# Moving the deferred shift block of the adaLN modulation one k-tile later in the first projection phase

A Trainium2 kernel in raw Bass, reviewed for correctness before it was run.

## The reference

~~~python
import math
import jax, jax.numpy as jnp
from jax import lax
import numpy as np
D_MODEL = 2048
BATCH = 1
SEQ = 512
DEPTH = 1
CTX_LEN = 256
GRID_W = 64
EPS = 1e-6
MIX_W = D_MODEL
HY_W = D_MODEL // 4
MLA_HEADS = 8
MLA_DN = 128
MLA_DR = 64
MLA_DV = 128
MLA_W = MLA_HEADS * MLA_DV
Q_RANK = D_MODEL // 4
KV_RANK = D_MODEL // 8
POOL_W = D_MODEL // 4
POOL_WINDOWS = (2, 4, 8, 16)
N_POOL_GROUPS = len(POOL_WINDOWS)
POOL_GROUP = POOL_W // N_POOL_GROUPS
SHORT_CONV = 3
FILTER_EMB = 33
FILTER_BANDS = (FILTER_EMB - 1) // 2
FILTER_HIDDEN = 64
DECAY_TARGET = 1e-2
FAST_DECAY = 0.3
SLOW_DECAY = 1.5
ROPE_BASE = 10000.0
Q_BLOCK = 128
ATTN_SCALE = (MLA_DN + MLA_DR) ** -0.5
OFF_HY = 0
OFF_HY_G = OFF_HY + 3 * HY_W
OFF_Q = OFF_HY_G + HY_W
OFF_KV = OFF_Q + Q_RANK
OFF_KR = OFF_KV + KV_RANK
OFF_MLA_G = OFF_KR + MLA_DR
OFF_POOL = OFF_MLA_G + MLA_W
OFF_POOL_G = OFF_POOL + POOL_W
N_IN = OFF_POOL_G + POOL_W
kernel_name = "hybrid_hyena_mla_pool_prefix_dit"
def rmsnorm(x, g):
    xf = x.astype(jnp.float32)
    y = xf * lax.rsqrt(jnp.mean(xf * xf, axis=-1, keepdims=True) + EPS)
    return (y * g.astype(jnp.float32)).astype(x.dtype)
def adaln(cond, w_ada, b_ada):
    mod = jax.nn.silu(cond) @ w_ada + b_ada
    shift, scale, gate = jnp.split(mod[:, None, :], 3, axis=-1)
    return shift, scale, gate
def rope_tables(L):
    n_rows = L // GRID_W
    row = jnp.broadcast_to(jnp.arange(n_rows, dtype=jnp.float32)[:, None], (n_rows, GRID_W)).reshape(L)
    col = jnp.broadcast_to(jnp.arange(GRID_W, dtype=jnp.float32)[None, :], (n_rows, GRID_W)).reshape(L)
    n_freq = MLA_DR // 4
    inv = ROPE_BASE ** (-jnp.arange(n_freq, dtype=jnp.float32) / n_freq)
    ang = jnp.concatenate([row[:, None] * inv, col[:, None] * inv], axis=-1)
    return jnp.cos(ang), jnp.sin(ang)
def apply_rope(x, cos, sin):
    xf = x.astype(jnp.float32).reshape(*x.shape[:-1], -1, 2)
    x0, x1 = xf[..., 0], xf[..., 1]
    out = jnp.stack([x0 * cos - x1 * sin, x0 * sin + x1 * cos], axis=-1)
    return out.reshape(x.shape).astype(x.dtype)
def short_conv(u, w, b):
    L = u.shape[1]
    up = jnp.pad(u, ((0, 0), (1, 1), (0, 0)))
    return up[:, :L] * w[0] + up[:, 1:L + 1] * w[1] + up[:, 2:] * w[2] + b
def hyena_spectrum(L, w1, b1, freq, w2, b2, w3):
    f32 = jnp.float32
    t = jnp.linspace(0.0, 1.0, L, dtype=f32)[:, None]
    wpos = (2.0 * math.pi / L) * jnp.arange(L, dtype=f32)[:, None]
    bands = jnp.linspace(1e-4, FILTER_BANDS - 1, FILTER_BANDS, dtype=f32)[None, :]
    feats = jnp.concatenate([t, jnp.cos(bands * wpos), -jnp.sin(bands * wpos)], axis=-1)
    h = jnp.sin(freq * (feats @ w1 + b1))
    h = jnp.sin(freq * (h @ w2 + b2))
    h = (h @ w3).astype(f32).reshape(L, 2, 2, HY_W)
    deltas = jnp.abs(jnp.linspace(math.log(DECAY_TARGET) / SLOW_DECAY,
                                  math.log(DECAY_TARGET) / FAST_DECAY, HY_W, dtype=f32))
    h = h * jnp.exp(-t[:, :, None, None] * deltas)
    k = jnp.concatenate([h[:, :, 0], jnp.zeros_like(h[:1, :, 0]), h[:0:-1, :, 1]], axis=0)
    k = k * lax.rsqrt(jnp.sum(k * k, axis=0, keepdims=True) + EPS)
    return jnp.fft.rfft(k, axis=0)
def fft_long_conv(z, k_f, bias):
    L = z.shape[1]
    zf = z.astype(jnp.float32)
    y = jnp.fft.irfft(jnp.fft.rfft(zf, n=2 * L, axis=1) * k_f, n=2 * L, axis=1)[:, :L]
    return (y + zf * bias.astype(jnp.float32)).astype(z.dtype)
def hyena_mix(u, lp):
    L = u.shape[1]
    u = short_conv(u, lp["hy_conv_w"], lp["hy_conv_b"])
    v, x1, x2 = jnp.split(u, 3, axis=-1)
    k_f = hyena_spectrum(L, lp["hf_w1"], lp["hf_b1"], lp["hf_freq"], lp["hf_w2"], lp["hf_b2"], lp["hf_w3"])
    z = x1 * fft_long_conv(v, k_f[:, 0], lp["hy_bias"][0])
    return x2 * fft_long_conv(z, k_f[:, 1], lp["hy_bias"][1])
def mla_queries(u_q, q_norm_g, w_uq, rope):
    B, L, _ = u_q.shape
    q = (rmsnorm(u_q, q_norm_g) @ w_uq).reshape(B, L, MLA_HEADS, MLA_DN + MLA_DR)
    q_nope, q_rope = q[..., :MLA_DN], q[..., MLA_DN:]
    if rope is not None:
        q_rope = apply_rope(q_rope, rope[0][:, None, :], rope[1][:, None, :])
    return q_nope, q_rope
def mla_keys(u_kvr, kv_norm_g, w_ukv, rope):
    B, L, _ = u_kvr.shape
    kv = (rmsnorm(u_kvr[..., :KV_RANK], kv_norm_g) @ w_ukv).reshape(B, L, MLA_HEADS, MLA_DN + MLA_DV)
    k_rope = u_kvr[..., KV_RANK:]
    if rope is not None:
        k_rope = apply_rope(k_rope, rope[0], rope[1])
    return kv[..., :MLA_DN], k_rope, kv[..., MLA_DN:]
def attend(q_nope, q_rope, k_nope, k_rope, v):
    s = (jnp.einsum('bqhd,bkhd->bhqk', q_nope, k_nope)
         + jnp.einsum('bqhr,bkr->bhqk', q_rope, k_rope))
    p = jax.nn.softmax(s.astype(jnp.float32) * ATTN_SCALE, axis=-1).astype(v.dtype)
    return jnp.einsum('bhqk,bkhd->bqhd', p, v)
def blocked_attend(q_nope, q_rope, k_nope, k_rope, v):
    B, L, H, _ = q_nope.shape
    nb = L // Q_BLOCK
    qn = q_nope.reshape(B, nb, Q_BLOCK, H, MLA_DN).swapaxes(0, 1)
    qr = q_rope.reshape(B, nb, Q_BLOCK, H, MLA_DR).swapaxes(0, 1)
    o = lax.map(lambda qb: attend(qb[0], qb[1], k_nope, k_rope, v), (qn, qr))
    return o.swapaxes(0, 1).reshape(B, L, H * MLA_DV)
def pool_mix(u, w_pool, pool_scale):
    B, L, _ = u.shape
    uf = u.astype(jnp.float32).reshape(B, L, N_POOL_GROUPS, POOL_GROUP)
    cs = jnp.pad(jnp.cumsum(uf, axis=1), ((0, 0), (1, 0), (0, 0), (0, 0)))
    t = jnp.arange(L)[:, None]
    halves = jnp.asarray(np.array([w // 2 for w in POOL_WINDOWS], dtype=np.int32))[None, :]
    lo = jnp.clip(t - halves, 0, L)
    hi = jnp.clip(t + halves, 0, L)
    gid = jnp.arange(N_POOL_GROUPS)[None, :]
    mean = (cs[:, hi, gid] - cs[:, lo, gid]) / (hi - lo).astype(jnp.float32)[None, :, :, None]
    d = (mean - uf).astype(u.dtype)
    y = jnp.einsum('blgc,gcd->blgd', d, w_pool).reshape(B, L, POOL_W)
    return y * pool_scale
def mixer(u, keys, lp, rope, blocked):
    B, L, _ = u.shape
    hy = hyena_mix(u[..., OFF_HY:OFF_HY_G], lp) * jax.nn.silu(u[..., OFF_HY_G:OFF_Q])
    q_nope, q_rope = mla_queries(u[..., OFF_Q:OFF_KV], lp["q_norm_g"], lp["w_uq"], rope)
    if blocked:
        att = blocked_attend(q_nope, q_rope, *keys)
    else:
        att = attend(q_nope, q_rope, *keys).reshape(B, L, MLA_W)
    mla = att * jax.nn.silu(u[..., OFF_MLA_G:OFF_POOL])
    pool = pool_mix(u[..., OFF_POOL:OFF_POOL_G], lp["w_pool"], lp["pool_scale"]) * jax.nn.silu(u[..., OFF_POOL_G:])
    return jnp.concatenate([hy, mla, pool], axis=-1)
def setup_inputs(seed: int = 0) -> dict:
    key = jax.random.key(seed)
    ks = jax.random.split(key, 25)
    def nrm(k, shape, scale):
        return jax.random.normal(k, shape, jnp.float32) * scale
    return {
        "x": nrm(ks[0], (BATCH, SEQ, D_MODEL), 1.0),
        "c": nrm(ks[1], (BATCH, D_MODEL), 1.0),
        "ctx": nrm(ks[2], (BATCH, CTX_LEN, D_MODEL), 1.0),
        "c_ctx": nrm(ks[3], (D_MODEL,), 1.0),
        "norm_g": 1.0 + nrm(ks[4], (DEPTH, D_MODEL), 0.02),
        "w_ada": nrm(ks[5], (DEPTH, D_MODEL, 3 * D_MODEL), 0.5 * D_MODEL ** -0.5),
        "b_ada": nrm(ks[6], (DEPTH, 3 * D_MODEL), 0.02),
        "w_in": nrm(ks[7], (DEPTH, D_MODEL, N_IN), D_MODEL ** -0.5),
        "hy_conv_w": nrm(ks[8], (DEPTH, SHORT_CONV, 3 * HY_W), SHORT_CONV ** -0.5),
        "hy_conv_b": nrm(ks[9], (DEPTH, 3 * HY_W), 0.02),
        "hf_w1": nrm(ks[10], (DEPTH, FILTER_EMB, FILTER_HIDDEN), FILTER_EMB ** -0.5),
        "hf_b1": nrm(ks[11], (DEPTH, FILTER_HIDDEN), 0.02),
        "hf_freq": 1.0 + nrm(ks[12], (DEPTH, FILTER_HIDDEN), 0.02),
        "hf_w2": nrm(ks[13], (DEPTH, FILTER_HIDDEN, FILTER_HIDDEN), FILTER_HIDDEN ** -0.5),
        "hf_b2": nrm(ks[14], (DEPTH, FILTER_HIDDEN), 0.02),
        "hf_w3": nrm(ks[15], (DEPTH, FILTER_HIDDEN, 4 * HY_W), FILTER_HIDDEN ** -0.5),
        "hy_bias": nrm(ks[16], (DEPTH, 2, HY_W), 0.1),
        "q_norm_g": 1.0 + nrm(ks[17], (DEPTH, Q_RANK), 0.02),
        "w_uq": nrm(ks[18], (DEPTH, Q_RANK, MLA_HEADS * (MLA_DN + MLA_DR)), Q_RANK ** -0.5),
        "kv_norm_g": 1.0 + nrm(ks[19], (DEPTH, KV_RANK), 0.02),
        "w_ukv": nrm(ks[20], (DEPTH, KV_RANK, MLA_HEADS * (MLA_DN + MLA_DV)), KV_RANK ** -0.5),
        "w_pool": nrm(ks[21], (DEPTH, N_POOL_GROUPS, POOL_GROUP, POOL_GROUP), POOL_GROUP ** -0.5),
        "pool_scale": 1.0 + nrm(ks[22], (DEPTH, POOL_W), 0.1),
        "w_out": nrm(ks[23], (DEPTH, MIX_W, D_MODEL), MIX_W ** -0.5),
        "final_norm_g": 1.0 + nrm(ks[24], (D_MODEL,), 0.02),
    }
def reference(x, c, ctx, c_ctx, norm_g, w_ada, b_ada, w_in, hy_conv_w, hy_conv_b,
              hf_w1, hf_b1, hf_freq, hf_w2, hf_b2, hf_w3, hy_bias,
              q_norm_g, w_uq, kv_norm_g, w_ukv, w_pool, pool_scale, w_out, final_norm_g):
    rope = rope_tables(x.shape[1])
    x_l, x_c = x, ctx
    for l in range(DEPTH):
        last = l == DEPTH - 1
        lp = {"hy_conv_w": hy_conv_w[l], "hy_conv_b": hy_conv_b[l],
              "hf_w1": hf_w1[l], "hf_b1": hf_b1[l], "hf_freq": hf_freq[l],
              "hf_w2": hf_w2[l], "hf_b2": hf_b2[l], "hf_w3": hf_w3[l], "hy_bias": hy_bias[l],
              "q_norm_g": q_norm_g[l], "w_uq": w_uq[l],
              "w_pool": w_pool[l], "pool_scale": pool_scale[l]}
        sh, sc, gt = adaln(c, w_ada[l], b_ada[l])
        sh_c, sc_c, gt_c = adaln(c_ctx[None], w_ada[l], b_ada[l])
        h_l = rmsnorm(x_l, norm_g[l]) * (1.0 + sc) + sh
        h_c = rmsnorm(x_c, norm_g[l]) * (1.0 + sc_c) + sh_c
        u_l = h_l @ w_in[l]
        if last:
            u_c = h_c @ w_in[l][:, OFF_KV:OFF_MLA_G]
            u_c_kvr = u_c
        else:
            u_c = h_c @ w_in[l]
            u_c_kvr = u_c[..., OFF_KV:OFF_MLA_G]
        k_c = mla_keys(u_c_kvr, kv_norm_g[l], w_ukv[l], None)
        k_l = mla_keys(u_l[..., OFF_KV:OFF_MLA_G], kv_norm_g[l], w_ukv[l], rope)
        keys_all = (jnp.concatenate([k_l[0], k_c[0]], axis=1),
                    jnp.concatenate([k_l[1], k_c[1]], axis=1),
                    jnp.concatenate([k_l[2], k_c[2]], axis=1))
        out_l = mixer(u_l, keys_all, lp, rope, True)
        if not last:
            out_c = mixer(u_c, k_c, lp, None, False)
            x_c = x_c + gt_c * (out_c @ w_out[l])
        x_l = x_l + gt * (out_l @ w_out[l])
    return rmsnorm(x_l, final_norm_g)
_drawn_inputs = setup_inputs
def setup_inputs(seed=0):
    import zlib
    import numpy as np
    out = dict(_drawn_inputs(seed))
    spreads = {}
    factors = {'ctx': 8.0,
     'c_ctx': 4.641,
     'norm_g': 6.443,
     'hy_conv_b': 10.438,
     'hf_b1': 3.376,
     'hf_freq': 8.0,
     'hf_b2': 2.73,
     'q_norm_g': 52.717,
     'w_uq': 5.115,
     'kv_norm_g': 64.0,
     'pool_scale': 23.463,
     'final_norm_g': 8.164}
    for name, (base, spread) in spreads.items():
        noise = np.random.default_rng([zlib.crc32(name.encode()), seed]).standard_normal(out[name].shape)
        drawn = base * np.exp(spread * noise) if base else spread * noise
        out[name] = __import__('jax').numpy.asarray(drawn.astype(out[name].dtype))
    for name, factor in factors.items():
        out[name] = (out[name] * factor).astype(out[name].dtype)
    return out
~~~

## The kernel before

This version passed the check below.

Parts that the change does not touch are left out, as marked.

~~~python
import math
from contextlib import ExitStack
import numpy as np
import concourse.bass as bass
from concourse import mybir
F32 = mybir.dt.float32
F32R = mybir.dt.float32r
ALU = mybir.AluOpType
ACT = mybir.ActivationFunctionType
AX = mybir.AxisListType
P = 128
D = 2048
KT = D // P
L = 512
LC = 256
LK = L + LC
EPS = 1e-6
HEADS, DN, DR, DV = 8, 128, 64, 128
SCALE = (DN + DR) ** -0.5
HF = L // 2
P_BSH, P_BSC, P_NG = 0, 16, 32
P_CW, P_CB, P_HB, P_QG, P_KG, P_PS = 48, 84, 96, 104, 108, 110
N_PAR = 114
T_POOL, T_Q = 13, 17
U_KV = 21 * L
U_COLS = U_KV + 3 * LK
A_TILES = 5
B_GROUPS = 17
CH = 4
KW = 3
TF, TC = (4, 20), (9, 25)
NEIGHBOURS = (2, 2, 8, 8, 10, 10, 18, 19, 26, 26, 30, 34)
GATES = 39
INVERSE, UNTURNED = (6, 9), (7, 10)
X_STEPS = (0, 2, 4, 5, 7, 8, 9, 10)
EARLY, LATE = 2, 12
def block_of(k):
    return k + (k >= LATE)
def shifts_of(k):
    return (k + 1 if k >= LATE else LATE - 1 + k if k < EARLY else k - 1)
MAGIC = 1.5 * 2.0 ** 23
TWO_PI = (6.28125, 0.0019340515136719, 1.2556659e-06)
PI_MAX = 3.1415925
def backbone(nc, mem, t, out):
    U, UG, at = mem["U"], mem["UG"], mem["at"]
    ident, ones, eps = mem["ident"], mem["ones"], mem["eps"]
    with ExitStack() as ctx:
        def alloc(name, cols, dt=F32):
            return ctx.enter_context(nc.sbuf_tensor(name, [P, cols], dt))
        def sem(name):
            return ctx.enter_context(nc.semaphore(name))
        first_in, silu_c = alloc("first_in", 2 * KT + 131 + N_PAR + 2), alloc("silu_c", 2 * KT)
        cond, hf = first_in[:, 0:2 * KT], first_in[:, 2 * KT:2 * KT + 131]
        par, comb = first_in[:, 2 * KT + 131:2 * KT + 131 + N_PAR], first_in[:, 2 * KT + 131 + N_PAR:]
        mod, scale_bias = alloc("mod", 4 * KT), alloc("scale_bias", KT)
        nrm, small, shift_cols = alloc("nrm", 8), alloc("hy_small", 8), alloc("shift_cols", 8)
        psum = ctx.enter_context(nc.psum_tensor("pp", [P, 8, 512], F32))
        ps = [psum[:, i, :] for i in range(8)]
        AW = A_TILES * P
        FREE = 43.75
        h_hi, h_lo = at("h_hi", FREE, KT * L, F32R), at("h_lo", FREE + 16, KT * L, F32R)
        wb_hi = at("w_hi", FREE + 32, 2 * 1024, F32R)
        wb_raw, wb_lo = at("w_raw", FREE + 36, KW * 1024), at("w_lo", FREE + 36, KW * 1024, F32R)
        TAB, TMP = FREE + 42, FREE + 54
        c_in_place, tmp, rstd, rstd_c = at("c_raw", TAB, KT * LC), at("h_tmp", TAB + 8, 2 * LK), at("rstd", TAB + 11, L), at("rstd_c", TMP, LC)
        a_hi, a_lo = at("a_hi", FREE + 14, 2 * L, F32R), at("a_lo", FREE + 30, 2 * L, F32R)
        spread = at("silu_spread", FREE + 13, 32 * KT)
        shift_x, shift_c = at("shift_x", TMP + 0.5, AW), at("shift_c", TMP + 1.75, 3 * P)
        rows = at("mod_rows", TMP + 2.5, 256)
        ada = [at(f"ada_raw{s}", p, 4096) for s, p in enumerate((16, 24, FREE + 32))]
        wa_raw_ = at("wa_raw", 32, 2 * AW)
        wa_first = at("wa_first", FREE + 25, EARLY * AW)
        c_hi, c_lo = at("hc_hi", 34.5, 2 * LC, F32R), at("hc_lo", 35.5, 2 * LC, F32R)
        wa_hi, wa_lo = at("wa_hi", 36.5, 2 * AW, F32R), at("wa_lo", 39, 2 * AW, F32R)
        fwd_hi, fwd_raw, fwd_lo = at("fwd_hi", TAB, 1536, F32R), at("fwd_raw", TAB + 4, 1536), at("fwd_lo", TAB + 4, 1536, F32R)
        inv_hi, inv_raw, inv_lo = at("inv_hi", TAB + 3, L, F32R), at("inv_raw", TAB + 7, L), at("inv_lo", TAB + 7, L, F32R)
        by_time = [at(f"y_by_time{x}", p, L) for x, p in enumerate((TAB + 8, TAB + 10))]
        last_hi, last_raw, last_lo = at("last_hi", 42.75, 256, F32R), at("last_raw", 43.25, 256), at("last_lo", 43.25, 256, F32R)
        T = at("temps", TMP, 5 * L)
        K = at("spectrum", 8, 8 * L)
        Z = at("z_spec", 24, 4 * L)
        h2 = at("filter_hidden", 28, L, F32R)
        steps_ = at("filter_steps", FREE, 4 * L)
        feats, arg, turns = steps_[0:33, 0:L], steps_[0:64, L:2 * L], steps_[0:64, 3 * L:4 * L]
        sines = (steps_[0:64, 2 * L:3 * L], at("filter_sine", 42.75, L)[0:64, :])
        tap_hi, tap_lo = at("tap_hi", 29, 4 * L, F32R), at("tap_lo", 33, 4 * L, F32R)
        g_hi, g_lo = at("g_hi", 29, 4 * L, F32R), at("g_lo", 33, 4 * L, F32R)
        w3_raw, w3_lo, w3_hi = at("w3_raw", 0, 2 * L), at("w3_lo", 0, 2 * L, F32R), at("w3_hi", 2, 2 * L, F32R)
        zt_hi, zt_lo = at("zt_hi", 0, 2 * L, F32R), at("zt_lo", 2, 2 * L, F32R)
        gate_raw, gate_acc = at("w_gate_raw", TAB, 4096), at("gate_acc", TAB + 8, 2048)
        gate_hi, gate_lo = at("gate_hi", TAB, 2048, F32R), at("gate_lo", TAB + 8, 2048, F32R)
        head_raw, wh_lo_, wh_hi_ = at("wh_raw", FREE, 2560), at("wh_lo", FREE + 5, 2560, F32R), at("wh_hi", FREE + 16, 2560, F32R)
        q_hi, q_lo = at("q_hi", FREE + 10, 2 * L, F32R), at("q_lo", FREE + 12, 2 * L, F32R)
        qr = at("q_rope", FREE + 14, 2 * L, F32R)
        k_hi, k_lo = at("k_hi", FREE + 21, 2 * LK, F32R), at("k_lo", FREE + 24, 2 * LK, F32R)
        v_hi, v_lo = at("v_hi", FREE + 27, 6 * 256, F32R), at("v_lo", FREE + 30, 6 * 256, F32R)
        pt_hi, pt_lo = at("pt_hi", FREE + 33, 6 * L, F32R), at("pt_lo", TAB + 10, 6 * L, F32R)
        qn_hi, qn_lo = at("qn_hi", TAB, 4 * L, F32R), at("qn_lo", 16 + T_Q, 4 * L, F32R)
        kv_hi, kv_lo = at("kv_hi", TAB + 4, 2 * LK, F32R), at("kv_lo", 37, 2 * LK, F32R)
        kr_hi, kr_lo = at("kr_hi", TAB + 7, LK, F32R), (at("kr_lo0", 40, LK, F32R), at("kr_lo1", TAB + 8.5, LK, F32R))
        wp, edge, st = at("w_pool", TMP + 4, 4 * P), at("edge", 24.75, 64), at("softmax_stats", 24.875, 16)
        m_lo = at("m_lo", 0, KT * L, F32R)
        m_hi = [at(f"m_hi{k}", p, L, F32R) for k, p in enumerate(
            [TAB + i for i in range(7)] + [FREE + 39, FREE + 40, FREE + 41, FREE + 20, FREE + 9] + [16 + T_Q + i for i in range(4)])]
        wo_places = (FREE, FREE + 5, FREE + 10)
        wo_raw = [at(f"wo_raw{i}", p, 2048) for i, p in enumerate(wo_places)]
        wo_low_ = [at(f"wo_lo{i}", p, 2048, F32R) for i, p in enumerate(wo_places)]
        wo_high_ = [at("wo_hi0", 19, 2048, F32R), at("wo_hi1", FREE + 16, 2048, F32R)]
        gate_rows_, gain, y_out = at("gate_rows", 25, D), at("gain", TAB + 10, D), at("y", FREE + 21, 4 * D)
        out_tmp, ss, rs = at("out_tmp", TAB + 14, L), at("row_sums", TAB + 15, 16), at("row_scale", TAB + 15.25, 12)
        def x_tile(k):
            return UG[:, bass.ts(k, L)]
        def c_tile(k):
            return c_in_place[:, bass.ts(k, LC)]
        def wa_raw(j):
            return (wa_first if j < EARLY else wa_raw_)[:, (j % 2) * AW:(j % 2 + 1) * AW]
        def lane(x, s, n=1024, pitch=1024):
            return x[:, s * pitch:s * pitch + n]
        def tmp_of(i):
            return T[:, i * L:(i + 1) * L]
        def u(i):
            return U[:, i * L:(i + 1) * L]
        def ug(i):
            return UG[:, i * L:(i + 1) * L]
        def conv_raw(i):
            return ug(4 + i % 4) if i < 8 else (u(12), u(6), u(7), u(12))[i - 8]
        def conv_out(i):
            return u(i) if i < 8 else u(i - 4)
        def plain_out(e):
            if e < 10:
                return ug(e - 2)
            if e < 18:
                return ug(e - 14)
            if e < 22:
                return ug(e - 10)
            if e < 26:
                return u(T_Q + e - 22)
            if e < 30:
                return u(T_POOL + e - 26)
            return ug(e - 18)
        def halves(x, tile, half):
            return x[:, tile * L:(tile + 2) * L].rearrange("p (f c) -> p f c", f=2)[:, :, half * 256:(half + 1) * 256]
        def as2(x):
            return x.rearrange("p (f c) -> p f c", f=2)
        def quarters(x, a, step):
            y = x[:, a:a + 256]
            return bass.AP(tensor=y.tensor, offset=y.offset, ap=[list(y.ap[0]), [step, 2], [1, 256]])
        def backwards(x, a):
            y = x[:, a:a + L]
            return bass.AP(tensor=y.tensor, offset=y.offset, ap=[list(y.ap[0]), [-L, 2], [1, L]])
        def four(x):
            return x.rearrange("p (x f c) -> p x f c", x=2, f=2)
        def twice(x):
            return bass.AP(tensor=x.tensor, offset=x.offset, ap=[list(x.ap[0]), [0, 2], list(x.ap[1]), list(x.ap[2])])
        def forward_columns(x, pr, jt):
            return x * 768 + (256 + jt * 256 if pr else jt * P)
        def descending(x):
            y = x[:, 0:P]
            return bass.AP(tensor=y.tensor, offset=y.offset + L - 1, ap=[list(y.ap[0]), [-1, P]])
        FOLDS = (((0, 0), (1, 1)), ((1, 0), (0, 1)), ((2, 0), (2, 1)), ((3, 0), (3, 1)))
        taps_both, squares, total = Z[:, 0:2 * L], Z[:, 2 * L:4 * L], tmp_of(2)
        def decay(e):
            return tmp_of(3 + e % 2)
        def prob(s):
            return U[:, s * LK:(s + 1) * LK] if s < 2 else r_kv
        rope_c, rope_s = U[:, 3 * L:4 * L], U[:, 4 * L:5 * L]
# ... lines 167 to 170 left out
        WQ, WK, WV = (0, 1536), (1536, 2048), (2048, 2560)
# ... lines 172 to 200 left out
        a_hi_done, a_lo_done = sem("a_hi_done"), sem("a_lo_done")
        root_done = sem("root_done")
        ada_mm, rows_done, comb_mm = sem("ada_mm"), sem("rows_done"), sem("comb_mm")
        mod_done, mod_scale, first_x_in, scaled = sem("mod_done"), sem("mod_scale"), sem("first_x_in"), sem("scaled")
# ... lines 205 to 266 left out
        def _(eng):
# ... lines 268 to 277 left out
            def load_ada(b):
                if b >= 3:
                    eng.wait_ge(ada_mm, b - 2)
                dst, src = (ada[b % 3][:, 0:2048], t["w_scale"][b]) if b < EARLY else (ada[b % 3][:], t["w_ada"][b - EARLY])
                eng.dma_start(dst, src).then_inc(ada_in[b % 3], 16)
            def load_wa(j):
                if j >= 2:
                    eng.wait_ge(wa_lo_done, j - 1)
                if j >= EARLY + 2:
                    eng.wait_ge(row_sums, shifts_of(j - 2))
                eng.dma_start(wa_raw(j)[:, 0:AW - DR], t["wa"][j, :, :]).then_inc(wa_in[j % 2], 16)
# ... lines 289 to 296 left out
            for j in range(2, KT):
                if j == LATE:
                    load_ada(LATE)
                load_ada(block_of(j))
                if j % 2 == 0:
# ... lines 302 to 496 left out
        def _(eng):
# ... lines 498 to 520 left out
            def token_root(r):
                eng.wait_ge(sum_mm, r + 1)
                eng.activation(tmp[:, r * LC:(r + 1) * LC], ps[7][:, 256:512], ACT.Sqrt, bias=eps[:, 0:1], scale=1.0 / D).then_inc(root_done, 1)
            def tokens(k):
                if k >= KT - 2:
# ... lines 526 to 530 left out
            def rows_out(b):
                eng.wait_ge(ada_mm, b + 1)
                a = P if b < EARLY else 0
                eng.activation(rows[:, a:256], ps[7][:, a:256], ACT.Copy).then_inc(rows_done, 1)
            def shift_of(k, at_column):
                eng.activation(mod[:, 4 * k:4 * k + 2], ps[7][:, at_column:at_column + 2], ACT.Identity,
                               bias=par[:, P_BSH + k:P_BSH + k + 1], scale=1.0).then_inc(mod_done, 1)
            def modulation(j):
# ... lines 539 to 541 left out
                eng.activation(mod[:, 4 * j + 2:4 * j + 4], ps[7][:, 2:4], ACT.Identity, bias=scale_bias[:, j:j + 1],
                               scale=par[:, P_NG + j:P_NG + j + 1]).then_inc(mod_scale, 1)
                if j >= EARLY:
                    shift_of(j, 0)
            def late_shifts():
                eng.wait_ge(comb_mm, LATE + 1)
                for k in range(EARLY):
                    shift_of(k, 2 * k)
            def rows_of_w(j):
# ... lines 551 to 570 left out
            for j in range(KT - 1):
# ... lines 572 to 593 left out
                if j >= 12:
                    tokens(2 * j - 24)
                    tokens(2 * j - 23)
                if j + 2 == LATE:
                    rows_out(LATE)
                    late_shifts()
                if j + 2 < KT:
# ... lines 601 to 712 left out
            def context_root():
                eng.wait_ge(sum_mm, 4)
                eng.activation(prob(1)[:, 0:L], ps[4][:], ACT.Sqrt, bias=eps[:, 0:1], scale=1.0 / 256)
                eng.activation(prob(1)[:, L:LK], ps[5][:, 0:LC], ACT.Sqrt, bias=eps[:, 0:1], scale=1.0 / 256).then_inc(root_done, 1)
            def query_squares():
                eng.wait_ge(nrm_done, 2)
# ... lines 719 to 722 left out
            def query_root():
                eng.wait_ge(sum_mm, 5)
                eng.activation(tb, ps[4][:], ACT.Sqrt, bias=eps[:, 0:1], scale=1.0 / 512).then_inc(root_done, 1)
            def context_high():
                eng.wait_ge(comb_mm, KT + 2)
# ... lines 728 to 817 left out
            eng.wait_ge(sum_mm, 3)
            eng.activation(shift_cols[:], ps[7][:, 256:264], ACT.Copy).then_inc(root_done, 1)
            tokens(6)
            tokens(7)
            eng.wait_ge(root_done, 3)
            for i in range(2):
                eng.wait_ge(a_scaled, i + 1)
                eng.activation(conv_raw(i), ps[i][:], ACT.Identity, bias=shift_cols[:, i:i + 1], scale=1.0).then_inc(evA_done, 1)
            for n in range(4 * B_GROUPS):
# ... lines 827 to 830 left out
                if n == 0:
                    eng.activation(tmp[:, L:LK], ps[7][:, 0:256], ACT.Sqrt, bias=eps[:, 0:1], scale=1.0 / D).then_inc(root_done, 1)
                    for k in range(8, 12):
                        tokens(k)
# ... lines 835 to 966 left out
            for tok in range(4):
# ... lines 968 to 970 left out
                eng.activation(rs[:, 3 * tok + 1:3 * tok + 2], ss[:, 4 * tok + 3:4 * tok + 4], ACT.Sqrt, bias=rs[:, 3 * tok:3 * tok + 1],
                               scale=1.0 / D).then_inc(root_done, 1)
                eng.wait_ge(row_scale, tok + 1)
                eng.wait_ge(gained, 9 + tok)
# ... lines 975 to 982 left out
        def _(eng):
# ... lines 984 to 1006 left out
            def shifted(j):
                w = wa_raw(j)
                eng.wait_ge(wa_in[j % 2], 16 * (j // 2) + 16)
                eng.wait_ge(mod_done, shifts_of(j))
                if j == EARLY:
                    eng.memset(shift_x[:, AW - DR:AW], 0.0)
                    eng.memset(shift_c[:, 3 * P - DR:3 * P], 0.0)
                for dst, x, sh in ((shift_x[:, 0:AW - DR], w[:, 0:AW - DR], mod[:, 4 * j:4 * j + 1]),
                                   (shift_c[:, 0:3 * P - DR], w[:, 2 * P:AW - DR], mod[:, 4 * j + 1:4 * j + 2])):
                    if j == EARLY:
                        ins = eng.tensor_scalar(dst, x, sh, None, ALU.mult)
                    else:
# ... lines 1019 to 1037 left out
            def token_reciprocal(r):
                eng.wait_ge(root_done, r + 1)
                link(eng.reciprocal(rstd[:, r * LC:(r + 1) * LC], tmp[:, r * LC:(r + 1) * LC]))
            def scale(k):
# ... lines 1042 to 1055 left out
            def context_factor():
                eng.wait_ge(root_done, 4)
                link(eng.reciprocal(tmp[:, L:LK], tmp[:, L:LK]))
            def context_normed(i):
# ... lines 1060 to 1081 left out
            for j in range(KT - 1):
                first_tokens(j + 1)
                first_context(j + 1)
                if j == 0:
                    reduced(1)
                if j + 1 >= EARLY:
                    shifted(j + 1)
                if j == 0:
# ... lines 1090 to 1105 left out
                if j >= 11:
                    scale(2 * j - 22)
                    scale(2 * j - 21)
                if j + 2 == LATE:
                    for k in range(EARLY):
                        shifted(k)
            def chunk_low(n):
# ... lines 1113 to 1256 left out
            def context_reciprocal(part):
                eng.wait_ge(root_done, 5)
                a, b = part * 256, part * 256 + 256
                link(eng.reciprocal(r_kv[:, a:b], prob(1)[:, a:b]))
# ... lines 1261 to 1399 left out
            for n in range(4 * B_GROUPS):
# ... lines 1401 to 1505 left out
                if n in (59, 60):
                    eng.wait_ge(root_done, 6)
                    half = tb[:, (n - 59) * 256:(n - 58) * 256]
                    link(eng.reciprocal(half, half))
# ... lines 1510 to 1585 left out
                    queries(2 * p + 3)
            wo_low(1)
            for k in range(4, 8):
                mixed(k)
            gate(7)
            wo_low(2)
            for k in range(8, 16):
                mixed(k)
            wo_low(3)
            eng.wait_ge(gate_out, 1)
            eng.wait_ge(xr_in, 80)
            for n in range(4, 16):
                wo_low(n)
                if 11 <= n < 15:
                    gate_into(n + 1)
                if n % 4 == 1 and n > 4:
                    for tok in range(4):
                        residual(n // 4 - 1, tok)
            for tok in range(4):
                r = rs[:, 3 * tok:3 * tok + 1]
                eng.wait_ge(osq_done, 9 + tok)
                link(eng.tensor_reduce(r, ss[:, 4 * tok:4 * tok + 3], AX.X, ALU.add))
                eng.tensor_scalar(r, r, 1.0 / D, EPS, ALU.mult, ALU.add).then_inc(row_sum, 1)
            for tok in range(4):
                residual(3, tok)
                r = rs[:, 3 * tok:3 * tok + 3]
                eng.wait_ge(root_done, tok + 7)
                eng.reciprocal(r[:, 2:3], r[:, 1:2]).then_inc(row_scale, 1)
                eng.wait_ge(row_scale, tok + 1)
                eng.wait_ge(gained, 9 + tok)
                mid, end = y_out[:, tok * D + 1024:tok * D + 1536], y_out[:, tok * D + 1536:(tok + 1) * D]
                eng.tensor_scalar(mid, mid, r[:, 2:3], None, ALU.mult).then_inc(fin_done, 1)
                eng.scalar_tensor_tensor(out=end, in0=end, scalar=r[:, 2:3], in1=gain[:, 1536:D], op0=ALU.mult, op1=ALU.mult).then_inc(fin_done, 1)
        @block.tensor
        def _(eng):
            def at_work(n):
                for _ in range(n):
                    eng.matmul(ps[5][:, 0:P], ones[:], ones[:], start=True, stop=True)
            def ada_vectors(b):
                if b:
                    eng.wait_ge(mod_scale, b - (b > LATE))
                if b > EARLY:
                    eng.wait_ge(mod_done, b - EARLY + (EARLY - 1) * (b > LATE))
                eng.wait_ge(ada_in[b % 3], 16 * (b // 3) + 16)
                n = P if b < EARLY else 256
                for kk in range(KT):
                    if b == 0 and kk == 8:
                        at_work(1)
                        eng.wait_ge(hf_in, 16)
                    strip = kk % 4
                    mm = eng.matmul(ps[7][32 * strip:32 * strip + 32, 256 - n:256], spread[:, 32 * kk:32 * kk + 32],
                                    ada[b % 3][:, kk * n:(kk + 1) * n], start=kk < 4, stop=kk >= KT - 4,
                                    tile_position=(0, 32 * strip))
                mm.then_inc(ada_mm, 1)
            def combine(b):
                eng.wait_ge(rows_done, b + 1)
                if b >= EARLY:
                    eng.matmul(ps[7][:, 0:2], rows[:, 0:P], comb[:], start=True, stop=True)
                eng.matmul(ps[7][:, 2:4], rows[:, P:2 * P], comb[:], start=True, stop=True).then_inc(comb_mm, 1)
            def tile(i, j):
                first, last, s = j == 0, j == KT - 1, j % 2
                hh, hl = a_hi[:, s * L:(s + 1) * L], a_lo[:, s * L:(s + 1) * L]
                ch, cl = lane(c_hi, s, LC, LC), lane(c_lo, s, LC, LC)
                a, b = (lane(w, s, AW, AW)[:, i * P:(i + 1) * P] for w in (wa_hi, wa_lo))
                if i == 4:
                    xs, cs = ((a, hh), (a, hl)), ((a, ch), (a, cl))
                else:
                    xs = ((a, hh), (b, hh), (a, hl)) if first else ((a, hh), (a, hl), (b, hh))
                    cs = ((a, ch), (a, cl), (b, ch))
                for n, (w, x) in enumerate(xs):
                    if first and i == 0 and n:
                        eng.wait_ge(*((a_lo_done, 1) if n == 2 else (wa_lo_done, 1)))
                    mm = eng.matmul(ps[i][:], w, x, start=first and n == 0, stop=last and n == len(xs) - 1)
                if i >= 2:
                    if j == 0 and i == 2:
                        eng.wait_ge(a_lo_done, 2)
                    o = ps[5 + (i - 2) // 2][:, (i % 2) * LC:(i % 2 + 1) * LC]
                    for n, (w, x) in enumerate(cs):
                        mm = eng.matmul(o, w, x, start=first and n == 0 and i != 3, stop=last and n == len(cs) - 1, skip_group_check=True)
                return mm
            def square_sums(r):
                eng.wait_ge(sum_done, KT)
                eng.matmul(ps[7][:, 256:512], ones[:], rstd[:, r * LC:(r + 1) * LC], start=True, stop=True).then_inc(sum_mm, 1)
            def shift_columns():
                eng.wait_ge(row_sums, KT)
                eng.wait_ge(csum_done, KT)
                eng.wait_ge(root_done, 2)
                for i in range(8):
                    w = shift_x[:, i * P:(i + 1) * P] if i < 5 else shift_c[:, (i - 5) * P:(i - 4) * P]
                    eng.matmul(ps[7][:, 256 + i:257 + i], w, ones[:, 0:1], start=True, stop=True)
                eng.matmul(ps[7][:, 0:256], ones[:], rstd_c[:], start=True, stop=True).then_inc(sum_mm, 1)
            def hidden(layer):
                if layer == 0:
                    eng.wait_ge(cond_in, 16)
                    eng.wait_ge(feat_in, 16)
                    eng.matmul(ps[6][0:64, :], hf[0:33, 0:64], feats, start=True, stop=True).then_inc(mlp_mm, 1)
                else:
                    eng.wait_ge(mlp_sin, 1)
                    eng.matmul(ps[6][0:64, :], hf[0:64, 64:128], sines[0], start=True, stop=True).then_inc(mlp_mm, 1)
            eng.wait_ge(const, 1)
            at_work(4)
            hidden(0)
            eng.wait_ge(silu_done, 2)
            ada_vectors(0)
            at_work(2)
            combine(0)
            at_work(4)
            for j in range(KT):
                if j:
                    eng.wait_ge(wa_lo_done, j + 1)
                    eng.wait_ge(a_lo_done, 2 * j + 1)
                else:
                    eng.wait_ge(wa_hi_done, 1)
                    eng.wait_ge(a_hi_done, 1)
                if j == 1:
                    eng.wait_ge(ident_in, 16)
                for i in range(A_TILES):
                    if i == 2 and j:
                        eng.wait_ge(a_lo_done, 2 * j + 2)
                    if j == 0 and i == 4:
                        eng.wait_ge(mlp_arg, 3)
                    mm = tile(i, j)
                    if j == 0 and i == 1:
                        combine(1)
                        hidden(1)
                    if i == 0 and j + 1 < KT:
                        if j in (11, 12):
                            eng.wait_ge(root_done, j - 10)
                        ada_vectors(block_of(j + 1))
                    if j + 2 == LATE and i == 3:
                        eng.wait_ge(root_done, 1)
                        ada_vectors(LATE)
                    if i == 1 and 0 < j < KT - 1:
                        combine(block_of(j + 1))
                    if j + 2 == LATE and i == 4:
                        combine(LATE)
                    if i == 1 and j in (10, 11):
                        square_sums(j - 10)
                    if j == KT - 1 and i < 2:
                        mm.then_inc(mmA_done, 1)
                        if i == 1:
                            shift_columns()
                mm.then_inc(mmA_done, 1)
            def products(n, k, i):
                kk = (n % CH) * CH + k
                hh, hl = h_hi[:, kk * L:(kk + 1) * L], h_lo[:, kk * L:(kk + 1) * L]
                o, ol = (n % 2) * 1024 + k * 256 + i * P, (n % KW) * 1024 + k * 256 + i * P
                a, b = wb_hi[:, o:o + P], wb_lo[:, ol:ol + P]
                for m, (w, x) in enumerate(((a, hh), (a, hl), (b, hh))):
                    mm = eng.matmul(ps[i][:], w, x, start=(kk == 0 and m == 0), stop=(kk == KT - 1 and m == 2))
                return mm
            def half_chunk(n, part):
                c, g = n % CH, n // CH
                if part == 0:
                    eng.wait_ge(wb_lo_done, n + 1)
                    if g == 0:
                        eng.wait_ge(h_lo_done, 4 * c + 4)
                if c == 0:
                    if g:
                        eng.wait_ge(ev_done, 2 * g - 1 + part)
                    else:
                        eng.wait_ge(evA_done, 1 + part)
                if c in (0, 3):
                    for k in range(CH):
                        mm = products(n, k, part)
                    if c == 3:
                        mm.then_inc(tile_mm, 1)
                else:
                    for k in (2 * part, 2 * part + 1):
                        for i in range(2):
                            mm = products(n, k, i)
                if c < 3 and part:
                    mm.then_inc(mmc_done, 1)
            def passes(dst, ws, xs, first, last):
                for m, (w, x) in enumerate(((ws[0], xs[0]), (ws[0], xs[1]), (ws[1], xs[0]))):
                    mm = eng.matmul(dst, w, x, start=first and m == 0, stop=last and m == 2)
                return mm
            def taps(o, l):
                n = 4 * o + l
                eng.wait_ge(fixed_lo, 4 if o else 1)
                eng.wait_ge(mlp_sin, 4)
                if n:
                    eng.wait_ge(taps_mul, n)
                    if l == 0:
                        eng.wait_ge(by_time_done, 4)
                else:
                    eng.wait_ge(evA_done, 5)
                    eng.wait_ge(root_done, 4)
                for d in range(2):
                    w = h2[:, l * P:(l + 1) * P]
                    eng.matmul(ps[6 + d][:], w, w3_hi[:, d * L:(d + 1) * L], start=True, stop=False)
                    mm = eng.matmul(ps[6 + d][:], w, w3_lo[:, d * L:(d + 1) * L], start=False, stop=True)
                mm.then_inc(taps_mm, 1)
            def spectrum(o, l):
                n = 4 * o + l
                pr, jt, r = l // 2, l % 2, n % 2
                eng.wait_ge(taps_lo, n + 1)
                eng.wait_ge(fixed_lo, 2)
                if l == 0 and o:
                    eng.wait_ge(y_done, 4)
                for x in (1, 0):
                    if l == 2:
                        eng.wait_ge(*((k_even, o + 1) if x else (k_done, 5 * o + 1)))
                    b = (2 * r + x) * L
                    for ft in range(2 if pr else 1):
                        a = forward_columns(x, pr, jt) + ft * P
                        bank = 2 + 2 * x + ft if pr else 2 + 2 * jt + x
                        mm = passes(ps[bank][:], (fwd_hi[:, a:a + P], fwd_lo[:, a:a + P]),
                                    (tap_hi[:, b:b + L], tap_lo[:, b:b + L]), jt == 0 or not pr, jt == 1 or not pr)
                mm.then_inc(spec_mm, 1)
            def norms(o):
                eng.wait_ge(sq_sum, 4 * o + 4)
                eng.wait_ge(taps_mul, 4 * o + 4)
                for c in range(4):
                    mm = eng.matmul(ps[7][:, c:c + 1], total[:, c * P:(c + 1) * P], ones[:, 0:1], start=True, stop=True)
                mm.then_inc(norm_mm, 1)
            def gate_sums():
                eng.wait_ge(gate_cut, 2)
                eng.wait_ge(y_done, 8)
                for c, b in enumerate((2, 3, 6, 7)):
                    for half in (gate_hi, gate_lo):
                        mm = eng.matmul(ps[b][:], ones[:].bitcast(F32R), half[:, c * L:(c + 1) * L], start=half is gate_hi, stop=half is gate_lo)
                mm.then_inc(comb_mm, 1)
            def transposes(n):
                o, half = n // 2, n % 2
                if half:
                    eng.wait_ge(zt_lo_done, 2 * n)
                else:
                    eng.wait_ge(norm_root, o + 1)
                if o:
                    eng.wait_ge(y_done, 2 * half + 2)
                else:
                    eng.wait_ge(conv_done, 2 * half + 2)
                for b in range(2):
                    for jt in range(2):
                        for cc in range(2):
                            src = u(2 * half + cc)[:, b + 2 * jt::4]
                            mm = eng.transpose(ps[6 + b][:, jt * 256 + cc * P:jt * 256 + (cc + 1) * P], src, ident[:])
                    mm.then_inc(tr_done, 1)
            def forward(n):
                o, half = n // 2, n % 2
                eng.wait_ge(zt_lo_done, 2 * n + 2)
                if half:
                    eng.wait_ge(f_done, 2 * n)
                else:
                    eng.wait_ge(k_done, 5 * o + 5)
                for x in range(2):
                    for pr in range(2):
                        for jt in range(2):
                            a, b = forward_columns(x, pr, jt), (2 * pr + jt) * 256
                            hi, lo = fwd_hi[:, a:a + P], fwd_lo[:, a:a + P]
                            if pr and jt:
                                hi, lo = last_hi[:, x * P:(x + 1) * P], last_lo[:, x * P:(x + 1) * P]
                            mm = passes(ps[2 + 2 * x + pr][:, jt * 256:(jt + 1) * 256], (hi, lo),
                                        (zt_hi[:, b:b + 256], zt_lo[:, b:b + 256]), True, True)
                    mm.then_inc(f_mm, 1)
            def inverse(n):
                o = n // 2
                eng.wait_ge(g_lo_done, 4 * n + 4)
                eng.wait_ge(fixed_lo, 3)
                if n % 2:
# ... lines 1847 to 2090 left out
OUT, RET = [L, D], (1, L, D)
def build(nc, t, out):
    with ExitStack() as ctx:
        def alloc(name, cols):
            return ctx.enter_context(nc.sbuf_tensor(name, [P, cols], F32))
# ... lines 2096 to 2101 left out
def layout(inputs):
# ... lines 2103 to 2122 left out
    late = np.stack([w_ada[:, :P].reshape(KT, P, P), w_ada[:, P:2 * P].reshape(KT, P, P)], axis=2)[:, :, None]
    blocks = np.concatenate([ss[:, :, EARLY:LATE], late, ss[:, :, LATE:]], axis=2)
    gate = w_ada[:, 2 * D:]
    w = np.pi * (2 * np.arange(HF) + 1) / (2.0 * L)
# ... lines 2127 to 2149 left out
    ang = np.tile(np.repeat(ang.T, 2, axis=0), (2, 1))
# ... lines 2151 to 2162 left out
    return {
        "rope_c": np.cos(ang).astype(f32), "rope_s": (np.sin(ang) * np.tile([[-1.0], [1.0]], (64, 1))).astype(f32),
        "edge": np.tile(edge.reshape(1, 64), (P, 1)),
# ... lines 2166 to 2172 left out
        "w3": np.ascontiguousarray(np.tile(f["hf_w3"][0].reshape(64, 2, 1024).transpose(1, 0, 2), (1, 2, 1))),
        "ident": np.eye(P, dtype=f32),
        "first": np.concatenate([np.stack([cols(f["c"], KT), cols(f["c_ctx"], KT)], axis=2).reshape(P, 2 * KT), hf, par,
                                 np.tile(np.eye(32, 2, dtype=f32), (4, 1))], axis=1).astype(f32),
        "xT": np.ascontiguousarray(f["x"][0].T.reshape(KT, P, L).transpose(1, 0, 2)).reshape(P, KT * L),
        "cT": np.ascontiguousarray(f["ctx"][0].T.reshape(KT, P, LC).transpose(1, 0, 2)).reshape(P, KT * LC),
        "w_scale": np.ascontiguousarray(ss[:, :, :EARLY, 1].transpose(2, 1, 0, 3)).reshape(EARLY, P, 2048),
        "w_ada": np.ascontiguousarray(blocks.transpose(2, 1, 0, 3, 4)).reshape(KT - EARLY + 1, P, 4096),
        "w_gate": np.ascontiguousarray(gate).reshape(KT, P, D),
        "wa": np.ascontiguousarray(wa),
        "wb": np.ascontiguousarray(wb).reshape(4 * B_GROUPS, P, CH * 256),
    }
def kernel(**inputs):
# ... lines 2186 to 2189 left out
    t = {n: nc.dram_tensor(f"in_{n}_dram", a.shape, mybir.dt.from_np(a.dtype), kind="ExternalInput").ap()
         for n, a in arrays.items()}
    out = nc.dram_tensor("out_dram", OUT, F32, kind="ExternalOutput").ap()
# ... lines 2193 to 2196 left out
~~~

## The change

The kernel computes the adaLN scales of the first two k-tiles up front and defers their two shift vectors to one extra weight block, streamed between the ordinary blocks. The change places that block after k-tile 12 instead of k-tile 11, so the order becomes blocks 2 to 12, the deferred block 13, then 14 to 16. `block_of`, `shifts_of`, the host layout and the loops on the sync, scalar, vector and tensor engines follow `LATE`. The tensor engine's wait before the deferred block moves from the first token root to the second, because both halves of the token square sums have now passed through the same PSUM bank.

~~~diff
--- before.py
+++ after.py
@@ -32,9 +32,9 @@
 NEIGHBOURS = (2, 2, 8, 8, 10, 10, 18, 19, 26, 26, 30, 34)
 GATES = 39
 INVERSE, UNTURNED = (6, 9), (7, 10)
 X_STEPS = (0, 2, 4, 5, 7, 8, 9, 10)
-EARLY, LATE = 2, 12
+EARLY, LATE = 2, 13
 def block_of(k):
     return k + (k >= LATE)
 def shifts_of(k):
     return (k + 1 if k >= LATE else LATE - 1 + k if k < EARLY else k - 1)
@@ -1712,9 +1712,9 @@
                         if j in (11, 12):
                             eng.wait_ge(root_done, j - 10)
                         ada_vectors(block_of(j + 1))
                     if j + 2 == LATE and i == 3:
-                        eng.wait_ge(root_done, 1)
+                        eng.wait_ge(root_done, 2)
                         ada_vectors(LATE)
                     if i == 1 and 0 < j < KT - 1:
                         combine(block_of(j + 1))
                     if j + 2 == LATE and i == 4:
~~~

## The check

The check is the build for the chip, then a run in the instruction-level simulator with its race detector on. The run must end, and the outputs must be finite and agree with the reference within bounds. The ways it can end:

A. it passes
B. a data race: two accesses to the same memory (SBUF, PSUM or DRAM) that nothing orders, a PSUM bank conflict among them
C. a semaphore race: a wait that different increments can meet, or an increment or clear that is not ordered with a wait and can change what the wait sees
D. deadlock or hang: instructions wait on each other for ever, whether the build finds the cycle, the simulator stops, or the run times out
E. NaN or inf turns up in an output or on the way
F. wrong values: finite, but they differ from the reference by more than the check allows
G. a read of memory that was never written or still holds another tile's data, or an access out of bounds
H. the build refuses the kernel: no space, an operand or instruction that the hardware rules do not allow, or a check of the builder such as low-precision accumulation
I. the chip stops the program with an error

## The review, before the run

**PSUM bank 7, the riskiest place.** The tensor engine writes columns 0–255 (`ada_vectors`), 0–3 (`combine`) and 256–511 (`square_sums`). ScalarE reads all of them.
- The order at j=11 is now: tile 0, wait `root_done` 1, block 12, tile 1, `combine(12)`, `square_sums(1)`, tiles 2 and 3, wait `root_done` 2, block 13, tile 4, `combine(13)`.
- Without the edit, block 13 would write the bank while `token_root(1)` reads it. `eng.wait_ge(root_done, 2)` closes that.
- At j=10, block 11 and `square_sums(0)` are now followed by block 12, behind the existing j=11 wait for root 1.
- `combine` directly followed by `square_sums` already occurred at j=10 and j=11, and it is keyed on j, so that pattern is unchanged.

**Is `root_done` 2 reachable?** `token_root(1)` needs `sum_mm` 2, issued after tile 1 of j=11. It must precede `rows_out(13)` in ScalarE's program. Its call is not shown. In the old version `token_root(0)` had to precede `rows_out(12)` at j=10, or that version would have hung. A matching call for r=1 at j=11 satisfies the new order. This is the least certain point.

**Counts in `ada_vectors`.**
- b=13: `mod_scale` ≥ 13 (modulations 0–12) and `mod_done` ≥ 11 (shifts 2–12). Both are reached.
- b=14: `mod_scale` ≥ 13 and `mod_done` ≥ 14−2+1 = 13, which includes both late shifts. The bank is therefore not rewritten while `late_shifts` reads it.
- `ada_in[1]` for b=13 needs 80; blocks 1, 4, 7, 10 and 13 give five increments of 16.
- `rows_done` and `comb_mm` run 12, 13, 14 in order. `late_shifts` waits for 14, which `combine(13)` supplies.

**`shifts_of` against program order.** k=2..12 gives 1..11, k=0,1 gives 12,13, and k=13..15 gives 14..16.
- VectorE runs `shifted(12)` at j=11, then `shifted(0)` and `shifted(1)` at the end of j=11, then `shifted(13)`. `row_sums` matches.
- `j == EARLY` still initialises the accumulators first.

**DMA loads.**
- `load_ada(13)` waits for `ada_mm` 11, so block 10 has left slot 1. Block 14 waits for 12.
- `load_wa(14)` waits for `row_sums` 11 (`shifted(12)`), and `load_wa(15)` waits for 14 (`shifted(13)`). Each slot is released by its own reader.
- No cycle appears. `load_wa(15)` needs VectorE j=12, which needs late shifts that depend only on tensor work of j=11.
- Block 14 stays the last in `ada[2]`, the slot overlapping `wb_hi` and `wb_raw`. Any hidden wait on it keeps its meaning.

**`wa_first` lives longer.** It covers FREE+25 to FREE+27.5, which is `h_lo` tiles 9, 10 and half of 11. ScalarE reaches `tokens(8)` to `tokens(11)` only after `sum_mm` 3. That follows `eng.wait_ge(row_sums, KT)` in `shift_columns`, so both late reads are finished.

**Late shifts against `tokens(0)`.** The gap shrinks. VectorE's `scale(0)` now precedes `shifted(0)`, so `scaled` no longer implies that the shifts are complete. Another path remains: `modulation(13)` must precede `tokens(0)` on ScalarE and depends on `combine(14)`. That follows `ada_vectors(14)`, which waited for `mod_done` 13. The same-engine read after write is ordered.

**VectorE at j=11.** `scale(0)` and `scale(1)` need root 2. The tensor engine's tiles of j=11 need only operands prepared during j=10, so there is no circular wait.

**Layout and numerics.** `blocks` concatenates 11 + 1 + 3 = 15 slices, matching `KT - EARLY + 1`. The indexing `b - EARLY` puts the late block at 11, that is b=13. Only the summation order of the shift columns changes, in fp32. No allocation, shape or dtype changes.

Chances: A 0.85, B 0.05, C 0.01, D 0.06, E 0.005, F 0.015, G 0.005, H 0.004, I 0.001.

Forecast: A.

## The result

The version passed the check. It also gave the right result on a Trainium2 chip.

## An earlier try

An earlier version of this change failed with a semaphore race:

~~~text
SemaphoreRace: PE (I-4069) waits for semaphore $109 ada_in2 >= 16, which can be met by SP (I-181) (incremented it to 16) and also by SP (I-182) (incremented it to 32): on hardware the wait may pass after either.
~~~

From that version to this one:

~~~diff
--- before.py
+++ after.py
@@ -27,19 +27,19 @@
 A_TILES = 5
 B_GROUPS = 17
 CH = 4
 KW = 3
 TF, TC = (4, 20), (9, 25)
 NEIGHBOURS = (2, 2, 8, 8, 10, 10, 18, 19, 26, 26, 30, 34)
 GATES = 39
 INVERSE, UNTURNED = (6, 9), (7, 10)
 X_STEPS = (0, 2, 4, 5, 7, 8, 9, 10)
-EARLY, LATE = 2, 12
+EARLY, LATE = 2, 13
 def block_of(k):
     return k + (k >= LATE)
 def shifts_of(k):
     return (k + 1 if k >= LATE else LATE - 1 + k if k < EARLY else k - 1)
 MAGIC = 1.5 * 2.0 ** 23
 TWO_PI = (6.28125, 0.0019340515136719, 1.2556659e-06)
 PI_MAX = 3.1415925
 def backbone(nc, mem, t, out):
     U, UG, at = mem["U"], mem["UG"], mem["at"]
@@ -273,23 +273,19 @@
                 eng.dma_start(UG[:, a:(p + 1) * 1024], t["xT"][:, a:(p + 1) * 1024]).then_inc(x_in[p % 4], 16)
             def load_c(p):
                 if p >= 2:
                     eng.wait_ge(csq, 2 * p - 2)
                 eng.dma_start(c_in_place[:, p * L:(p + 1) * L], t["cT"][:, p * L:(p + 1) * L]).then_inc(c_in[p % 2], 16)
             def load_ada(b):
                 if b >= 3:
                     eng.wait_ge(ada_mm, b - 2)
                 dst, src = (ada[b % 3][:, 0:2048], t["w_scale"][b]) if b < EARLY else (ada[b % 3][:], t["w_ada"][b - EARLY])
-                if b < EARLY:
-                    eng.dma_start(dst, src).then_inc(ada_in[b % 3], 16)
-                else:
-                    eng.dma_start(dst[:, 0:2048], src[:, 0:2048]).then_inc(ada_in[b % 3], 16)
-                    eng.dma_start(dst[:, 2048:4096], src[:, 2048:4096]).then_inc(ada_in[b % 3], 16)
+                eng.dma_start(dst, src).then_inc(ada_in[b % 3], 16)
             def load_wa(j):
                 if j >= 2:
                     eng.wait_ge(wa_lo_done, j - 1)
                 if j >= EARLY + 2:
                     eng.wait_ge(row_sums, shifts_of(j - 2))
                 eng.dma_start(wa_raw(j)[:, 0:AW - DR], t["wa"][j, :, :]).then_inc(wa_in[j % 2], 16)
             eng.dma_start(ada[0][:, 0:1024], t["w_scale"][0, :, 0:1024]).then_inc(ada_in[0], 16)
             eng.dma_start(ada[0][:, 1024:2048], t["w_scale"][0, :, 1024:2048]).then_inc(hf_in, 16)
             load_wa(0)
@@ -1624,24 +1620,21 @@
         def _(eng):
             def at_work(n):
                 for _ in range(n):
                     eng.matmul(ps[5][:, 0:P], ones[:], ones[:], start=True, stop=True)
             def ada_vectors(b):
                 if b:
                     eng.wait_ge(mod_scale, b - (b > LATE))
                 if b > EARLY:
                     eng.wait_ge(mod_done, b - EARLY + (EARLY - 1) * (b > LATE))
-                first_half = 32 * (b // 3) + 16 - (16 if b % 3 < EARLY and b >= 3 else 0)
-                eng.wait_ge(ada_in[b % 3], first_half)
+                eng.wait_ge(ada_in[b % 3], 16 * (b // 3) + 16)
                 n = P if b < EARLY else 256
                 for kk in range(KT):
-                    if b >= EARLY and kk == 8:
-                        eng.wait_ge(ada_in[b % 3], first_half + 16)
                     if b == 0 and kk == 8:
                         at_work(1)
                         eng.wait_ge(hf_in, 16)
                     strip = kk % 4
                     mm = eng.matmul(ps[7][32 * strip:32 * strip + 32, 256 - n:256], spread[:, 32 * kk:32 * kk + 32],
                                     ada[b % 3][:, kk * n:(kk + 1) * n], start=kk < 4, stop=kk >= KT - 4,
                                     tile_position=(0, 32 * strip))
                 mm.then_inc(ada_mm, 1)
             def combine(b):
@@ -1714,19 +1707,19 @@
                     mm = tile(i, j)
                     if j == 0 and i == 1:
                         combine(1)
                         hidden(1)
                     if i == 0 and j + 1 < KT:
                         if j in (11, 12):
                             eng.wait_ge(root_done, j - 10)
                         ada_vectors(block_of(j + 1))
                     if j + 2 == LATE and i == 3:
-                        eng.wait_ge(root_done, 1)
+                        eng.wait_ge(root_done, 2)
                         ada_vectors(LATE)
                     if i == 1 and 0 < j < KT - 1:
                         combine(block_of(j + 1))
                     if j + 2 == LATE and i == 4:
                         combine(LATE)
                     if i == 1 and j in (10, 11):
                         square_sums(j - 10)
                     if j == KT - 1 and i < 2:
                         mm.then_inc(mmA_done, 1)
~~~

## Which parts matter

Each of these was run through the same check:

- the change without its part at lines 36 to 36 (from `EARLY, LATE = 2, 12`) of the kernel before: deadlocked ("DeadlockException: Deadlock detected! / simulate(): machine quiescent with 8 timeline(s) still parked — deadlock: /   core 0 I-1056: parked on SemWait { wait: SyncWait { sync_type: semaphore, id: 129, ant_name: Some("ada_mm"), wait_mode: sem_ge_imm, wait_value: Some(13), wait_reg: None }, receive_overhead_ns: 8 }")
- the change without its part at lines 1716 to 1716 (from `eng.wait_ge(root_done, 1)`) of the kernel before: failed with a data race ("PsumBankConflict: PSUM bank conflict (core 0): PE WRITE(pp) and the earlier Activation READ(pp) both use PSUM bank 7, partitions 0-31, and nothing orders them: the earlier instruction is Activation instruction #115 and engine PE is only synchronized with Activation instructions through #111. Two engines may not access one 2048-byte PSUM bank within the same 32-partition quadrant at the same time, reads included and whether or not their bytes overlap (here partitions 0-127 on Activation and 0-31 on PE): the bank is one single-ported RAM per partition and ")

## Why

**PSUM bank 7 and the wait before the deferred block.** This place decides the change. `square_sums(r)` writes `ps[7][:, 256:512]`, `token_root(r)` on ScalarE reads it and increments `root_done`, and `ada_vectors` then writes columns 0 to 255 of the same bank. The columns are disjoint, but the bank is the unit that counts. The Trainium skill's page on PSUM says that two engines on one bank and quadrant collide even at disjoint columns.

With `LATE` = 13, `if j + 2 == LATE and i == 3:` fires at j = 11. On the tensor engine that trip runs as follows.
- After tile 0 come the wait for `root_done` 1 and then block 12.
- After tile 1 come `combine(12)` and `square_sums(1)`.
- After tile 3 comes block 13.

A wait for 1 after tile 3 would add nothing, because the wait after tile 0 has already met it. Only `eng.wait_ge(root_done, 2)` covers the read by `token_root(1)`.

The run without this part failed with `PsumBankConflict`: a PE write against an earlier Activation read in bank 7, with PE synchronized only through Activation instruction #111 while the read is #115. Block 12's readers are covered by the waits in `ada_vectors(13)` (`mod_scale` 13, `mod_done` 11). `token_root(1)` is therefore the reader that fits. The message does not name it.

**The wait must also not ask too early.** With `LATE` = 12 and the wait at 2, the wait stands at j = 10. The increment to 2 comes from `token_root(1)`, which needs `sum_mm` 2 from `square_sums(1)`. That instruction stands at j = 11, later in the tensor engine's own program, so the engine waits for work behind itself. Block 12 is never multiplied and `ada_mm` stays at 12. The run without the `LATE` part deadlocked, and the one waiter printed is parked on `ada_mm` with value 13, which agrees. Both `rows_out(12)` and `load_ada(15)` wait for that value, and the message does not say which it was.

So the two lines only work together: the root number follows the trip.

**Reachability.** `rows_out(13)` waits for `ada_mm` 14, which lies behind the new wait. `token_root(1)` must therefore come before it on ScalarE. That call is in lines left out; the pass shows that the order holds.

**Other old waits.** The `j in (11, 12)` waits stay. The one at j = 11 now does real work, since it orders block 12 behind `token_root(0)`. The one at j = 12 is already met by the new wait.

**Counts that follow `LATE`.**
- `ada_vectors(14)` asks for `mod_done` 13: shifts 2 to 12 give 11, and the two late shifts make 13.
- `late_shifts` asks for `comb_mm` 14, which `combine(13)` supplies.
- The host concatenates 11 + 1 + 3 = 15 blocks, and the late one has index 11 = 13 − `EARLY`.

A literal 12 left in any of these would have shifted a count or a block. That was not run.

**`ada_in`.** The earlier try split each load from block 2 on into two DMAs on one semaphore. Its wait for 16 on `ada_in2`, which is block 2's first-half value, could be met by I-181 or by I-182. This version issues one DMA per block. `load_ada(b)` waits for `ada_mm` b − 2, so the previous block in that slot has been consumed before its semaphore is raised again. Block 0 still loads in halves, but on two semaphores, `ada_in[0]` and `hf_in`. The earlier try had `LATE` = 12, so it says nothing about the move itself.

**Not settled.** What orders `modulation`'s read of bank 7 against `square_sums`, issued right after `combine`, stands in lines left out. That pattern was in the version that passed before. No timing is shown, so any gain is open.

## On a chip

The chip run shown gave the right result. One correct run does not by itself prove the order on bank 7: the PSUM page says that colliding reads near the edge of the overlap can return wrong data without the error being raised, so the ordering rests on the `root_done` wait in the code and on the race detector. Whether the move saves time is not shown.

## The review in hindsight

The forecast was right. The deciding step was the first one: "Without the edit, block 13 would write the bank while `token_root(1)` reads it. `eng.wait_ge(root_done, 2)` closes that." The run with that part left out failed as a PSUM bank conflict in bank 7. The next step, asking whether `root_done` 2 can be reached before `rows_out(13)`, was the right second question, and it said openly that the ScalarE call was not printed.

The review did not say that the wait for 1 would have been already met by the one after tile 0 of the same trip. That is the reason the old number would have ordered nothing.

One sentence on the loads is incomplete: "`load_wa(15)` needs VectorE j=12, which needs late shifts that depend only on tensor work of j=11." `shifted(13)` also waits for `mod_done` 14, which is shift 13, and that needs block 14, combined at j = 12. The conclusion stands: `load_ada(14)` itself waits only for `ada_mm` 12, and the run ended without a deadlock.

## What to carry to other kernels

When a step moves to another loop trip, recount every literal wait beside it. A number that was right one trip earlier may already be met and order nothing, as the bank conflict showed; a number raised without the move may depend on work later in the same engine's program, as the deadlock showed. Judge whether two engines may touch PSUM at once by bank and quadrant, not by columns. When one load is split into two DMAs that are in flight together and a wait asks for the first half alone, give each half its own semaphore.
